# A change to a kernel

A Trainium2 kernel in raw Bass. Each change is traced through the code before it is run; then its result is given, and at the end why.

## The inputs

From the reference program:

~~~python
D_MODEL = 1024
BATCH = 1
SEQ = 256
DEPTH = 2
D_FF = 2816
NORM_EPS = 1e-6
N_BRANCH = 4
GDN_HEADS = 4
GDN_DK = 64
GDN_DV = 64
GDN_CONV = 4
GDN_CHUNK = 64
S5_GROUPS = 16
S5_GROUP_WIDTH = 16
S5_STATE = 64
S5_WIDTH = S5_GROUPS * S5_GROUP_WIDTH
LRU_WIDTH = 256
LRU_BLOCKS = 4
LRU_BLOCK_WIDTH = LRU_WIDTH // LRU_BLOCKS
LRU_CONV = 4
LRU_C = 8.0
RET_HEADS = 4
RET_DK = 64
RET_DV = 64
RET_CHUNK = 128
ROPE_BASE = 10000.0
BRANCH_WIDTH = 256
IN_SPLITS = (
    GDN_HEADS * (2 * GDN_DK + GDN_DV),
    GDN_HEADS * GDN_DV,
    GDN_HEADS,
    GDN_HEADS,
    S5_WIDTH,
    LRU_WIDTH,
    LRU_WIDTH,
    RET_HEADS * RET_DK,
    RET_HEADS * RET_DK,
    RET_HEADS * RET_DV,
    RET_HEADS * RET_DV,
    N_BRANCH * D_MODEL,
)
N_IN = sum(IN_SPLITS)
kernel_name = "hybrid_gdn_s5_rglru_retnet_macaron"
F32 = jnp.float32
~~~

The reference program's inputs, by name, type and shape:

~~~text
x: float32 [1, 256, 1024]
positions: int32 [1, 256]
ffn1_norm: float32 [2, 1024]
ffn1_w_gate: float32 [2, 1024, 2816]
ffn1_w_up: float32 [2, 1024, 2816]
ffn1_w_down: float32 [2, 2816, 1024]
mix_norm: float32 [2, 1024]
w_in: float32 [2, 1024, 6920]
gdn_conv_w: float32 [2, 4, 768]
gdn_a_log: float32 [2, 4]
gdn_dt_bias: float32 [2, 4]
gdn_norm_w: float32 [2, 64]
s5_lambda_re: float32 [2, 16, 64]
s5_lambda_im: float32 [2, 16, 64]
s5_b_re: float32 [2, 16, 64, 16]
s5_b_im: float32 [2, 16, 64, 16]
s5_c_re: float32 [2, 16, 16, 64]
s5_c_im: float32 [2, 16, 16, 64]
s5_d: float32 [2, 16, 16]
s5_log_dt: float32 [2, 16]
s5_w_glu: float32 [2, 256, 256]
s5_b_glu: float32 [2, 256]
lru_conv_w: float32 [2, 4, 256]
lru_conv_b: float32 [2, 256]
lru_w_a: float32 [2, 4, 64, 64]
lru_b_a: float32 [2, 256]
lru_w_i: float32 [2, 4, 64, 64]
lru_b_i: float32 [2, 256]
lru_lambda: float32 [2, 256]
ret_norm_w: float32 [2, 256]
w_branch: float32 [2, 4, 256, 1024]
w_out: float32 [2, 1024, 1024]
ffn2_norm: float32 [2, 1024]
ffn2_w_gate: float32 [2, 1024, 2816]
ffn2_w_up: float32 [2, 1024, 2816]
ffn2_w_down: float32 [2, 2816, 1024]
final_norm: float32 [1024]
~~~

## The kernel

This version passes the check below. Parts that the changes do not touch are left out, as marked.

~~~python
import math
import numpy as np
import concourse.bass as bass
from concourse import mybir
from contextlib import ExitStack
F32 = mybir.dt.float32
F32R = mybir.dt.float32r
ALU = mybir.AluOpType
ACT = mybir.ActivationFunctionType
P = 128
SEQ, DM, DFF, DEPTH = 256, 1024, 2816, 2
KD = DM // P
MF = DFF // P
NB = 4
NH, DH = 4, 64
NCH = SEQ // 64
NST = 8
EPS = 1e-6
RAW_SLOTS = 3
SLOTS = 4
SLOT = 1024
LEVELS = 6
GELU_C = math.sqrt(2.0 / math.pi)
TWO_PI = 2.0 * math.pi
ROUND = 12582912.0
GRID = 384.0
PI_C = [float(np.float32(x)) for x in (6.28125, 0.0019350051879882812, 3.0199159819567e-07)]
PI_SAFE = 3.1415925
SIN_SCALE = 6.283185
PCOLS = {}
_at = 0
for _name, _n in [("n1", 8), ("nm", 8), ("n2", 8), ("gconv", 24), ("dtb", 1), ("alog", 1), ("gnorm", 1),
                  ("lre", 8), ("lim", 8), ("ldt", 8), ("s5d", 2), ("bglu", 2), ("lconv", 8), ("lcb", 2),
                  ("lba", 2), ("lbi", 2), ("lam", 2), ("rnorm", 2), ("sbr", 256), ("sbi", 256),
                  ("scr", 256), ("sci", 256), ("wglu", 512), ("wa", 256), ("wi", 256)]:
    PCOLS[_name] = (_at, _at + _n)
    _at += _n
NPAR = _at
# ... lines 39 to 46 stand in the diff
EARLY = CCOLS["bo"][0]
PROJ = ["ba", "qkv0", "qkv1", "qkv2", "lx", "ly", "su", "z", "rq", "rk", "rg", "rv"]
SLAB = 53152
DOWN_K = [(0, 8), (8, 15), (15, 22)]
def _pieces():
    out = []
    def pair(name):
        out.extend([(f"{name}.0", 8, None), (f"{name}.1", 8, name)])
    def first_two(a, b):
        out.extend((f"{name}.{o}", 8, name if o else None) for o in range(2) for name in (a, b))
    def ffn(f):
        first_two(f"gu{f}_0", f"gu{f}_1")
        for m in range(2, MF):
            pair(f"gu{f}_{m}")
        for j in range(4):
            for o in range(2):
                for n, (a, b) in enumerate(DOWN_K):
                    if j == 3:
                        unit = f"dn{f}_3{'ab'[o]}" if n == 2 else None
                    else:
                        unit = f"dn{f}_{j}" if (o, n) == (1, 2) else None
                    out.append((f"dn{f}_{j}.{3 * o + n}", b - a, unit))
    ffn(1)
    for name in PROJ:
        if name == "ba":
# ... lines 72 to 84 left out
NP = len(PIECES)
PIECE_INDEX = {name: i for i, (name, _, _) in enumerate(PIECES)}
UNIT_PIECES = {}
for _i, (_name, _, _) in enumerate(PIECES):
    UNIT_PIECES.setdefault(_name.split(".")[0], []).append(_i)
# ... lines 90 to 93 left out
for _name, _n, _ in STREAM:
    PIECE_AT[_name] = _at
    _at += P * P * _n
BY_POOL = [i for i, (_n, _, _) in enumerate(PIECES)
           if _n.startswith("mg") or _n in [f"g{_k}.1" for _k in range(11, 16)] + ["gu1_0.0", "wo0.0", "wo1.0"]]
# ... lines 99 to 103 left out
LEVEL_UNITS = [()] + [("xy",)] * (LEVELS - 2) + [("ty",)]
SIDE = ([("lr", "act"), ("li", "act"), ("l2q", "act"), ("l2k", "act"), ("rowt", "act"), ("eb", "act"),
         ("ktr", "dve"), ("vtr", "dve")]
        + [(n, "dve") for n in ("gb0", "gb1", "kk0", "bb0", "kk1", "bb1", "qk0", "qk1")]
        + [u for lv in range(LEVELS) for u in
# ... lines 109 to 117 left out
class Now:
    layer = 0
class Units:
    def __init__(self, order, banks):
        self.order, self.banks = [(layer, name, engine) for layer in range(DEPTH) for name, engine in order], banks
        self.index = {(layer, name): i for i, (layer, name, _) in enumerate(self.order)}
        self.names = {name for name, _ in order}
    def at(self, name):
        return self.index[Now.layer, name]
# ... lines 127 to 131 left out
        return sum(1 for _, _, engine in self.order[:i + 1] if engine == self.order[i][2])
# ... lines 133 to 137 left out
PER_LAYER = {"xf": 3 * (KD - 1), "xh": 3 * KD, "hh": 2 * MF, "hidden": 2 * MF, "squares": 15, "sums": 3, "rms": 3, "inv_rms": 3, "normed_dve": 3 * KD // 2, "normed_pool": 3 * KD // 2, "lowc": 2 * LEVELS, "sum_high": KD, "summed": KD, "merged": KD, "s5s": NST, "s5x": NST, "s5y": NST, "pool": NST}
def trunk(nc, weights, params, consts, positions, x_in, y_out):
    ctx = ExitStack()
    with ctx:
# ... lines 142 to 144 left out
        def sb(name, cols, dt=F32, over=None, skip=0):
            if over is None:
# ... lines 147 to 149 left out
            else:
                place[name] = place[over] + skip
            return nc.alloc_sbuf_tensor_at(name, [P, cols], dt, offset=base + 4 * place[name])
        def two(name, n=2, t=SEQ, dt=F32, over=None, skip=0):
            return sb(name, n * t, dt, over, skip)[:].rearrange("p (k t) -> p k t", k=n)
# ... lines 155 to 160 left out
        xh = two("xh", KD, dt=F32R)
        wide = sb("wide", 32 * SEQ)[:].rearrange("p (k t) -> p k t", k=32)
        hh = two("hh", MF, dt=F32R, over="wide")
# ... lines 164 to 174 left out
        brh = sb("brh", 8 * SEQ, F32R, over="flat8")[:].rearrange("p (n k t) -> p n k t", n=NB, k=2)
# ... lines 176 to 178 left out
        hl = two("hl", MF, dt=F32R, over="big")
        def mats(i):
            return big[:, i * 8 * P:i * 8 * P + 4 * P].rearrange("p (h t j c) -> p h t j c", h=2, t=2, j=2)
        dec, attn, low, mt = (mats(i) for i in (0, 1, 2, 5))
        mxy = big[:, 24 * P:32 * P].rearrange("p (h c) -> p h c", h=2)
        mx, my = (big[:, 24 * P:32 * P].rearrange("p (h n t j c) -> p h n t j c", h=2, n=2, t=2, j=2)[:, :, n] for n in range(2))
        chunks = [slice(0, 64), slice(64, P)]
        lowc = dec
        flat = lambda m: m.rearrange("p h t j c -> p h (t j c)")
        kbe, kdec, vb = (qkvp[:, 2 * i:2 * i + 2, 3:] for i in range(3))
        uu = big[:, 22 * SEQ:24 * SEQ].rearrange("p (k t) -> p k t", k=2)
        wT = big[:, 8 * SEQ:10 * SEQ].rearrange("p (k t) -> p k t", k=2)
        state = big[:, 10 * SEQ:11 * SEQ].rearrange("p (t c) -> p t c", t=2)
        egb, qdec = two("egb"), two("qdec")
        rows, rowT = two("rows", 1)[:, 0, :], two("rowT", 2, P)
        tmpA, tmpB, tmpC, tmpD, tmpE, tmpF = (two("tmp" + c) for c in "ABCDEF")
        brl = [two("brl0", dt=F32R, over="qkv"), two("brl1", dt=F32R, over="qkv", skip=2 * SEQ),
               two("brl2", dt=F32R, over="egb"), two("brl3", dt=F32R, over="qkv", skip=4 * SEQ)]
        small = sb("small", 176)
        ropec, ropes = two("ropec", 1)[:, 0, :], two("ropes", 1)[:, 0, :]
        mx_sq = big[:, 32 * P:40 * P].rearrange("p (k t) -> p k t", k=4)
        turns_a, turns_b = flat8, ret
        squared = flat8
        s5n = lxp[:, :, 3:]
        go = ly
        scm = big[:, 16 * SEQ:16 * SEQ + 4 * 384].rearrange("p (h c) -> p h c", h=4)
        psum = [ctx.enter_context(nc.psum_tensor(f"bank{i}", [P, 512], F32)) for i in range(8)]
        main = Units(MAIN, psum[0:4])
        side = Units(SIDE, psum[4:7])
# ... lines 208 to 214 stand in the diff
        def S(name):
            if name in once:
                return once[name]
            if (Now.layer, name) not in per_layer:
                per_layer[Now.layer, name] = nc.alloc_semaphore(f"{name}_{Now.layer}")
            return per_layer[Now.layer, name]
        def since(name, n):
            return once[name], Now.layer * PER_LAYER[name] + n
        def par_(name, a=0, b=None):
            lo, hi = PCOLS[name]
            return par[:, lo + a:(lo + b if b is not None else hi)]
        def cst_(name, a=0, b=None):
            lo, hi = CCOLS[name]
            return cst[:, lo + a:(lo + b if b is not None else hi)]
        def of_chunk(ap, n):
            return ap.rearrange("p k (j n c) -> p k j n c", j=2, n=2)[:, :, :, n, :]
        def of_chunk_bank(unit):
            return side.bank(unit)[:, 0:256].rearrange("p (k j c) -> p k j c", k=2, j=2)
        def halves(ap, n=2):
            return ap.rearrange("p (k t) -> p k t", k=n)
# ... lines 235 to 240 stand in the diff
            sm[n] = small[:, 8 * i:8 * i + 8]
        eps_col, scratch, quarter_col = small[:, 150:151], small[:, 149:150], small[:, 148:149]
        rms_col, inv_rms = small[:, 172:174], small[:, 174:176]
        one_col = cst_("one")
        nega = small[:, 151:152]
        gnh = small[:, 152:153]
        rnh = small[:, 154:156]
        hba, hbi, hbg = small[:, 156:158], small[:, 158:160], small[:, 160:162]
        sp4, ly_, ls_, ls2, lq = (small[:, 162 + 2 * i:164 + 2 * i] for i in range(5))
        parts = [i for i, (_, _, unit) in enumerate(PIECES) if unit is None]
        def numbered(i):
            return PIECES[i % NP]
        def piece_used(i):
            layer, unit = i // NP, numbered(i)[2]
            if unit:
                return once["main"], main.index[layer, unit] + 1
            return once["part"], layer * len(parts) + parts.index(i % NP) + 1
        def low_ready(i):
            name, mine = ("low_pool", BY_POOL) if i % NP in BY_POOL else ("low_dve", BY_DVE)
            return once[name], i // NP * len(mine) + mine.index(i % NP) + 1
        def slot(ring, i):
            s0 = (i % (RAW_SLOTS if ring is raw else SLOTS)) * SLOT
            return ring[:, s0:s0 + P * numbered(i)[1]]
        def piece_at(name):
            return Now.layer * NP + PIECE_INDEX[name]
        def last_piece(unit):
            return Now.layer * NP + UNIT_PIECES[unit][-1]
        def weight_piece(i):
            name, n, _ = numbered(i)
            at = PIECE_AT[name]
            layer = (i // NP - (i % NP < RAW_SLOTS)) % DEPTH
            return weights[layer, at:at + P * P * n].rearrange("(p n) -> p n", p=P)
        def layer_params(layer):
            return params[(layer - 1) % DEPTH]
# ... lines 275 to 279 left out
        def sync_first(sp):
            sp.dma_start(ropec.bitcast(mybir.dt.int32), positions).then_inc(once["small_loads"], 16)
            sp.dma_start(cst[:, 0:EARLY], consts[:, 0:EARLY]).then_inc(once["small_loads"], 16)
            sp.dma_start(x, x_in).then_inc(once["x_load"], 16)
# ... lines 284 to 287 left out
            sp.dma_start(cst[:, EARLY:], consts[:, EARLY:]).then_inc(once["tables_load"], 16)
# ... lines 289 to 294 left out
        def vector_first(dve):
            n = [0]
            def link(ins):
                n[0] += 1
                ins.then_inc(once["pre_dve"], 1)
                dve.wait_ge(once["pre_dve"], n[0])
            ang, t, r = tmpA[:, 0, :], tmpB, tmpC
            dve.wait_ge(once["small_loads"], 32)
            link(nc.vector.tensor_copy(ang, ropec.bitcast(mybir.dt.int32)))
            link(nc.vector.tensor_scalar(ang, ang, cst_("freq"), None, ALU.mult))
# ... lines 305 to 307 left out
            link(nc.vector.scalar_tensor_tensor(r, t, -PI_C[0], over(ang, 2), ALU.mult, ALU.add))
# ... lines 309 to 311 left out
            nc.vector.tensor_scalar(r, r, PI_SAFE, -PI_SAFE, ALU.min, ALU.max).then_inc(once["remainders"], 1)
# ... lines 313 to 318 left out
        def scalar_first(act):
            act.wait_ge(once["x_load"], 16)
            for j in range(2):
                nc.scalar.activation(squared[:, 4 * j:4 * j + 4, :], x[:, 4 * j:4 * j + 4, :], ACT.Square).then_inc(once["squares_in"], 1)
            act.wait_ge(once["remainders"], 1)
# ... lines 324 to 331 left out
        def tensor_first(pe):
            pe.wait_ge(once["small_loads"], 32)
# ... lines 334 to 338 left out
        def sync_layer(sp):
            for i in range(max(Now.layer * NP, RAW_SLOTS), (Now.layer + 1) * NP):
                sp.wait_ge(*low_ready(i - RAW_SLOTS))
                sp.dma_start(slot(raw, i), weight_piece(i)).then_inc(once[f"raw{i % RAW_SLOTS}"], 16)
                if Now.layer + 1 < DEPTH and i == piece_at("dn2_0.0"):
# ... lines 344 to 346 left out
                    Now.layer += 1
                    sp.dma_start(par[:], layer_params(Now.layer)).then_inc(S("par"), 16)
                    Now.layer -= 1
        def tensor_layer(pe):
# ... lines 351 to 369 left out
            def keep_busy(n, bank=4):
                for _ in range(n):
                    mm(psum[bank][:, 0:P], ident, ident, start=True, stop=True)
# ... lines 373 to 382 left out
            def inverse_norms(norm):
                ps = main_bank(f"inv{norm}")
                for j in range(2):
                    last = mm(ps[:, j * P:(j + 1) * P], inv_rms[:, j:j + 1].to_broadcast([P, P]), ident, start=True, stop=True)
# ... lines 387 to 414 left out
            def ffn(f, which, which_after):
                first_two([f"gu{f}_0", f"gu{f}_1"], lambda k: norm_tile(which, k), 10 if f == 1 and Now.layer == 0 else 7)
# ... lines 417 to 437 left out
            if Now.layer:
# ... lines 439 to 452 left out
            pe.wait_ge(once["tables_load"], 16)
# ... lines 454 to 462 left out
            for unit, q0, ev in (("l2q", 0, 1), ("l2k", 2, 2)):
                pe.wait_ge(S("qk_sq"), ev)
                ps = side_bank(unit)
                for t in range(2):
                    last = mm(ps[:, t * SEQ:(t + 1) * SEQ], bo, mx_sq[:, q0 + t, :], start=True, stop=True)
# ... lines 468 to 471 left out
            for j in range(2):
                last = nc.tensor.transpose(ps[:, j * P:(j + 1) * P], rows[:, j * P:(j + 1) * P], ident)
# ... lines 474 to 486 left out
            for t in range(2):
                for hp in range(2):
                    h = 2 * t + hp
                    last = mm(ps[64 * hp:64 * hp + 64, t * SEQ:(t + 1) * SEQ], ident[0:32, h:h + 1].to_broadcast([32, 64]), rows[0:32], start=True, stop=True)
# ... lines 491 to 493 left out
            for unit, q0 in (("ktr", 2), ("vtr", 4)):
                ps = side_bank(unit)
                for j in range(2):
                    for t in range(2):
                        last = nc.tensor.transpose(ps[:, j * 256 + t * P:j * 256 + (t + 1) * P], qkv[:, q0 + t, j * P:(j + 1) * P], ident)
                last.then_inc(S("side"), 1)
            def over_all(unit, row, hp):
                ps = side_bank(unit)
                for t in range(2):
                    h = 2 * t + hp
                    for n, r in enumerate(chunks):
                        last = mm(halves(ps[r, t * P:(t + 1) * P]), ident[row:row + 32, row + h:row + h + 1].to_broadcast([32, 64]),
# ... lines 506 to 527 left out
            gate(3)
            def s5_in(s):
                ps = side_bank(f"pq{s}")
                r, c = slice(32 * (s % 4), 32 * (s % 4) + 32), (s // 4) * P
                mm(ps[:, 0:SEQ], par_("sbr", c, c + P)[r], su[r, s // 4, :], start=True, stop=True)
                mm(ps[:, SEQ:512], par_("sbi", c, c + P)[r], su[r, s // 4, :], start=True, stop=True).then_inc(S("side"), 1)
            def s5_out(s):
                pe.wait_ge(*since("s5x", s + 1))
                q = 32 * (s % 4)
                o = ybank[q:q + 32, (s // 4) * SEQ:(s // 4 + 1) * SEQ]
                xs = (tmpE, tmpF)[s % 2]
                mm(o, par_("scr", s * 32, s * 32 + 32), xs[:, 0, :], start=True, stop=False, tile_position=(0, q))
                mm(o, par_("sci", s * 32, s * 32 + 32), xs[:, 1, :], start=False, stop=True, tile_position=(0, q)).then_inc(S("s5y"), 1)
            pe.wait_ge(S("main_act"), main.taken("su"))
            for lv in range(LEVELS):
                for hp in range(2):
                    if lv == 0:
                        pe.wait_ge(S("y_first"), hp + 1)
                    else:
                        pe.wait_ge(*since("lowc", 2 * lv + hp + 1))
                    if lv == 1:
                        pe.wait_ge(S("side_act"), side.taken(f"t{hp}_0"))
                    if lv > 1:
                        pe.wait_ge(S("side_dve"), side.taken(f"xy{hp}_{lv - 1}"))
                    ps = side_bank(f"t{hp}_{lv}")
# ... lines 553 to 559 stand in the diff
                    if lv:
                        pe.wait_ge(S("side_act"), side.taken(f"t{hp}_{lv}"))
                    for n in LEVEL_UNITS[lv]:
                        ps = side_bank(f"{n}{hp}_{lv}")
                        for o, a, b in ((0, my, mt), (256, mt, my)) if n == "xy" else ((256, mt, my),):
                            for i in range(4):
                                t, j = i // 2, i % 2
                                for r in chunks:
                                    last = mm(ps[r, o + i * 64:o + (i + 1) * 64], a[r, hp, t, j, :], b[r, hp, t, j, :], start=True, stop=True)
                        last.then_inc(S("side"), 1)
                if lv < 4:
                    s5_in(2 * lv)
                    s5_in(2 * lv + 1)
                if 0 < lv < 5:
                    s5_out(2 * lv - 2)
                    s5_out(2 * lv - 1)
                if lv == 4:
                    pe.wait_ge(S("main_act"), main.taken("rv"))
                    for unit, src in (("rotq", rq), ("rotk", rk)):
                        ps = side_bank(unit)
                        for t in range(2):
                            last = mm(ps[:, t * SEQ:(t + 1) * SEQ], cst_("perm"), src[:, t, :], start=True, stop=True)
                        last.then_inc(S("side"), 1)
            gate(10)
            pe.wait_ge(S("side_dve"), side.taken(f"ty1_{LEVELS - 1}"))
            ps = side_bank("u")
            for h in range(NH):
                t, hp = h // 2, h % 2
                for j in range(2):
                    o = j * 256 + h * DH
                    for r in chunks:
                        last = mm(ps[r, o:o + DH], my[r, hp, t, j, :], vb[r, j, h * DH:(h + 1) * DH], start=True, stop=True)
            last.then_inc(S("side"), 1)
            for n, r in enumerate(chunks):
                ps = side_bank(f"w{n}")
                for i in range(4):
                    t, j = i // 2, i % 2
                    for hp in range(2):
                        h = 2 * t + hp
                        last = mm(ps[64 * hp:64 * hp + 64, i * 64:(i + 1) * 64], kbe[r, j, h * DH:(h + 1) * DH], my[r, hp, t, j, :], start=True, stop=True)
# ... lines 600 to 628 left out
            def means(unit, src):
                ps = side_bank(unit)
                for t in range(2):
                    last = mm(ps[:, t * SEQ:(t + 1) * SEQ], bo, src[:, t, :], start=True, stop=True)
# ... lines 633 to 703 left out
        def scalar_layer(act):
            A = nc.scalar.activation
            chain = [0]
            def link(ins):
                chain[0] += 1
                ins.then_inc(S("act"), 1)
                act.wait_ge(S("act"), chain[0])
            split = highs
            def split_to(n):
                for i in range(split[0], min(n, DEPTH * NP)):
# ... lines 714 to 716 left out
                    A(slot(whi, i), slot(raw, i), ACT.Copy).then_inc(once["high"], 1)
                split[0] = max(split[0], n)
            def ahead(unit):
                split_to(last_piece(unit) + 3)
            def squares(which):
                name = ("dn1_", "wo", "dn2_")[which]
                for unit, tiles in ((f"{name}0", slice(0, 2)), (f"{name}1", slice(2, 4)), (f"{name}2", slice(4, 6)),
                                    (f"{name}3a", slice(6, 7)), (f"{name}3b", slice(7, 8))):
                    if tiles.start == 6:
                        split_to(last_piece(f"{name}3"))
                    else:
                        ahead(unit.rstrip("b"))
                    if tiles.start == 7:
                        A(scratch, eps_col, ACT.Sqrt)
                    act.wait_ge(S("main_dve"), main.taken(unit))
                    A(squared[:, tiles, :], x[:, tiles, :], ACT.Square).then_inc(S("squares"), 1)
            def high_inputs(norm, which):
                for k in range(KD):
                    if k < KD - 1:
                        act.wait_ge(*since("xf", which * (KD - 1) + k + 1))
                    else:
                        act.wait_ge(S("main_dve"), main.taken(f"inv{norm}"))
                    A(xh[:, k, :], flat8[:, k, :], ACT.Copy).then_inc(S("xh"), 1)
                    if k % 4 == 3:
                        split_to(split[0] + 1)
            def high_merged():
                for k in range(KD):
# ... lines 744 to 749 stand in the diff
                    last = A(rms_col[:, j:j + 1], sum_banks[j][:, 0:1], ACT.Sqrt, bias=eps_col, scale=1.0 / DM)
                last.then_inc(S("rms"), 1)
            def high_hidden(f, m):
                act.wait_ge(S("main_dve"), main.taken(f"gu{f}_{m}"))
                A(hh[:, m, :], tmpC[:, m % 2, :], ACT.Copy).then_inc(S("hh"), 1)
            def silus(f, ms):
                for m in ms:
                    ahead(f"gu{f}_{m}")
                    act.wait_ge(S("main"), main.ready(f"gu{f}_{m}"))
                    if m >= 2:
                        act.wait_ge(S("main_dve"), main.taken(f"gu{f}_{m - 2}"))
                    A(tmpB[:, m % 2, :], main.bank(f"gu{f}_{m}")[:, 0:SEQ], ACT.Silu).then_inc(S(f"silu{f}"), 1)
                    if m:
                        high_hidden(f, m - 1)
                if m == MF - 1:
                    high_hidden(f, m)
            split_to(Now.layer * NP + 2)
            high_inputs("1", 0)
            act.wait_ge(S("par"), 16)
            A(sm["dt"], par_("ldt"), ACT.Exp)
            A(nega, par_("alog"), ACT.Exp)
            link(A(lq, par_("lam"), ACT.Abs))
            A(ly_, lq, ACT.Exp, scale=-1.0).then_inc(S("pexp"), 1)
            act.wait_ge(S("pmul"), 1)
            A(sm["mag"], sm["lrdt"], ACT.Exp).then_inc(S("pexp"), 1)
            silus(1, range(0, 4))
            act.wait_ge(S("pang"), 1)
            A(sm["sn"], sm["r1"], ACT.Sin)
            A(sm["cs"], sm["r2"], ACT.Sin).then_inc(S("psin"), 1)
            silus(1, range(4, MF))
            split_to(piece_at("dn1_0.2") + 1)
            act.wait_ge(S("turns"), 1)
            A(sinE, turns_b, ACT.Sin, scale=SIN_SCALE).then_inc(S("tables"), 1)
            split_to(piece_at("dn1_0.4") + 1)
            act.wait_ge(S("tables"), 1)
            A(turns_b, turns_b, ACT.Abs).then_inc(S("tables"), 1)
# ... lines 786 to 791 stand in the diff
            split_to(piece_at("qkv1.0") + 1)
            act.wait_ge(S("main"), main.ready("ba"))
            A(tmpB[:, 0, :], main.bank("ba")[:, 0:SEQ], ACT.Identity, bias=par_("dtb")).then_inc(S("main_act"), 1)
            act.wait_ge(S("main_act"), main.taken("ba"))
            link(A(tmpF[:, 0, :], tmpB[:, 0, :], ACT.Abs))
            split_to(piece_at("qkv1.1") + 1)
            link(A(tmpF[:, 0, :], tmpF[:, 0, :], ACT.Exp, scale=-1.0))
            split_to(piece_at("qkv2.0") + 1)
            A(tmpF[:, 1, :], tmpF[:, 0, :], ACT.Ln, bias=1.0).then_inc(S("ln1p"), 1)
            A(tmpB[:, 1, :], tmpB[:, 0, :], ACT.Tanh, scale=0.5).then_inc(S("ln1p"), 1)
            def first_taps(i):
                act.wait_ge(S("main_act"), main.taken(f"qkv{i}"))
                for t in (2 * i, 2 * i + 1):
                    last = A(qkv[:, t, :], qkvp[:, t, 0:SEQ], ACT.Identity, scale=par_("gconv", t, t + 1))
                last.then_inc(S("taps"), 1)
            for i in range(3):
                ahead(f"qkv{i}")
                act.wait_ge(S("main"), main.ready(f"qkv{i}"))
                A(qkvp[:, 2 * i:2 * i + 2, 3:], halves(main.bank(f"qkv{i}")[:]), ACT.Identity).then_inc(S("main_act"), 1)
                if i:
                    first_taps(i - 1)
            act.wait_ge(S("gc"), 1)
            A(tmpF[:, 0, :], tmpC[:, 0, :], ACT.Exp)
            for n in range(NCH):
                c = slice(64 * n, 64 * n + 64)
# ... lines 817 to 877 left out
            A(brh[:, 2], griffin, ACT.Copy).then_inc(S("branch_high"), 1)
            ahead("g1")
            for hp in range(2):
                act.wait_ge(S("side_dve"), side.taken(f"gb{hp}"))
                A(flat(dec)[:, hp, :], flat(dec)[:, hp, :], ACT.Exp).then_inc(S("dec"), 1)
# ... lines 883 to 885 left out
            for lv in range(LEVELS):
                for hp in range(2):
                    act.wait_ge(S("side"), side.ready(f"t{hp}_{lv}"))
                    A(flat(mt if lv else mx)[:, hp, :], side.bank(f"t{hp}_{lv}")[:, 0:256], ACT.Identity).then_inc(S("side_act"), 1)
# ... lines 890 to 922 left out
            act.wait_ge(S("side"), side.ready("rv2"))
            A(tmpC, halves(side.bank("rv2")[:]), ACT.Sqrt, bias=eps_col).then_inc(S("side_act"), 1)
            act.wait_ge(S("s5_done"), 1)
            A(brh[:, 1], tmpF, ACT.Copy).then_inc(S("branch_high"), 1)
            gate(13)
            ahead("g14")
            gate(14)
            gate(15)
            high_merged()
            squares(1)
            rms(1)
            high_inputs("2", 2)
            silus(2, range(MF))
            squares(2)
            rms(2)
        def pool_layer(pool):
            tt = nc.gpsimd.tensor_tensor
            def low_parts(names):
                for i in [Now.layer * NP + i for i in BY_POOL if PIECES[i][0].split(".")[0] in names]:
                    pool.wait_ge(once["high"], i + 1)
                    tt(slot(wlo, i), slot(raw, i), r32(slot(whi, i)), ALU.subtract).then_inc(S("low_pool"), 1)
            def low_inputs(which):
                for k in range(1, KD, 2):
                    pool.wait_ge(*since("xh", which * KD + k + 1))
                    tt(xl[:, k, :], flat8[:, k, :], r32(xh[:, k, :]), ALU.subtract).then_inc(S("normed_pool"), 1)
            def low_branch(n, src):
                pool.wait_ge(S("branch_high"), {2: 1, 1: 2}[n])
                tt(brl[n], src, r32(brh[:, n]), ALU.subtract).then_inc(S(f"branch{n}"), 1)
            def level_blocks(lv):
                for hp in range(2):
                    if lv == 0:
                        pool.wait_ge(S("side_dve"), side.taken(f"qk{hp}"))
                    elif lv == 1:
                        pool.wait_ge(S("y_first"), hp + 1)
# ... lines 957 to 963 stand in the diff
                if s >= 1:
                    pool.wait_ge(*since("s5x", s))
                if s >= 2:
                    pool.wait_ge(*since("s5y", s - 1))
                tt(xs, ss, over(cosE[:, s, :], 2), ALU.mult)
                tt(s5n, ss, over(sinE[:, s, :], 2), ALU.mult).then_inc(S("pool"), 1)
                pool.wait_ge(*since("pool", s + 1))
                tt(xs[:, 0, :], xs[:, 0, :], s5n[:, 1, :], ALU.subtract)
                tt(xs[:, 1, :], xs[:, 1, :], s5n[:, 0, :], ALU.add).then_inc(S("s5x"), 1)
            def add_squares(which):
                for k in range(1, KD - 1):
                    pool.wait_ge(*since("squares", which * 5 + (k // 2 + 1 if k < 6 else 4)))
                    tt(squared[:, 0, :], squared[:, 0, :], squared[:, k, :], ALU.add).then_inc(S("sq_step" if k < KD - 2 else "sq_added"), 1)
                    if k < KD - 2:
                        pool.wait_ge(S("sq_step"), which * (KD - 3) + k)
            low_parts(["gu1_0"])
            low_inputs(0)
# ... lines 981 to 991 stand in the diff
                    level_blocks(lv + 1)
                if lv + 2 == LEVELS:
                    pool.wait_ge(*since("lowc", 2 * LEVELS))
                    nc.gpsimd.memset(state, 0.0).then_inc(S("state_zero"), 1)
                if lv < 4:
                    s5_back(2 * lv)
                    s5_back(2 * lv + 1)
            low_parts(["g11", "g12", "g13"])
            pool.wait_ge(S("side_dve"), side.taken("su2"))
            low_branch(2, griffin)
            low_parts(["g14", "g15"])
            low_branch(1, tmpF)
            low_parts([f"mg{m}" for m in range(KD)] + ["wo0", "wo1"])
            add_squares(1)
            low_inputs(2)
            add_squares(2)
        def vector_layer(dve):
            V = nc.vector
            chain = [0]
            def link(ins):
                chain[0] += 1
                ins.then_inc(S("dve"), 1)
                dve.wait_ge(S("dve"), chain[0])
            split = lows
            def split_to(n):
# ... lines 1017 to 1029 left out
            def normed(norm, which, wname):
                dve.wait_ge(S("main"), main.ready(f"inv{norm}"))
                ps = main.bank(f"inv{norm}")
                for k in range(KD):
                    last = V.scalar_tensor_tensor(flat8[:, k, :], x[:, k, :], par_(wname, k, k + 1), ps[:, 0:SEQ], ALU.mult, ALU.mult)
                    last.then_inc(*((S("xf"), 1) if k < KD - 1 else (S("main_dve"), 1)))
                    if (which, k) == (0, 2):
                        split_to(Now.layer * NP + 2)
# ... lines 1038 to 1068 left out
            if Now.layer:
# ... lines 1070 to 1073 left out
            split_to(Now.layer * NP + 3)
            lre, lim = par_("lre"), par_("lim")
            dve.wait_ge(S("par"), 16)
            one = cst_("one").to_broadcast([P, SEQ])
            V.tensor_tensor_scan(tmpF[:, 0, :], one, one, -1.0, ALU.mult, ALU.add).then_inc(S("tokens"), 1)
# ... lines 1079 to 1187 left out
            for n in range(NCH):
                c = slice(64 * n, 64 * n + 64)
                last = V.tensor_tensor_scan(tmpC[:, 0, c], cst_("one").to_broadcast([P, 64]), tmpC[:, 1, c], 0.0, ALU.mult, ALU.add)
# ... lines 1191 to 1257 left out
            V.scalar_tensor_tensor(qkv[:, 0:2, :], qkv[:, 0:2, :], 0.5 * DH ** -0.5, mx_sq[:, 0:2, :], ALU.mult, ALU.mult)
            V.scalar_tensor_tensor(qkv[:, 2:4, :], qkv[:, 2:4, :], 0.5, mx_sq[:, 2:4, :], ALU.mult, ALU.mult).then_inc(S("k_normed"), 1)
            dve.wait_ge(S("k_normed"), 1)
            dve.wait_ge(S("gelu_t"), 1)
            link(V.scalar_tensor_tensor(tmpD, tmpD, 1.0, ly, ALU.add, ALU.mult))
            V.scalar_tensor_tensor(griffin, tmpF, 0.5, tmpD, ALU.mult, ALU.mult).then_inc(S("griffin"), 1)
            ahead("g0")
            dve.wait_ge(S("side_act"), side.taken("eb"))
            V.tensor_tensor(qdec, qkv[:, 0:2, :], egb, ALU.mult).then_inc(S("dve_q"), 1)
            dve.wait_ge(S("side"), side.ready("ktr"))
            dve.wait_ge(S("side_act"), side.taken("rowt"))
            def cols(r, j):
                return rowT[:, j, 32 * r:32 * r + 4].unsqueeze(2).to_broadcast([P, 4, DH])
            def heads(ap):
                return ap.rearrange("p (h d) -> p h d", h=4)
            for j in range(2):
                ps = side.bank("ktr")[:, j * 256:(j + 1) * 256]
                V.tensor_tensor(heads(kbe[:, j, :]), heads(ps), cols(2, j), ALU.mult)
                last = V.tensor_tensor(heads(kdec[:, j, :]), heads(ps), cols(3, j), ALU.mult)
            last.then_inc(S("side_dve"), 1)
            dve.wait_ge(S("side"), side.ready("vtr"))
            for j in range(2):
                ps = side.bank("vtr")[:, j * 256:(j + 1) * 256]
                last = V.scalar_tensor_tensor(heads(vb[:, j, :]), heads(ps), 0.5, cols(1, j), ALU.mult, ALU.mult)
            last.then_inc(S("side_dve"), 1)
            def branch(n, src):
# ... lines 1284 to 1290 stand in the diff
                for t in range(2):
                    for j in range(2):
                        o = (t * 2 + j) * 64
                        h = 2 * t + hp
                        last = V.tensor_scalar(dec[:, hp, t, j, :], ps[:, o:o + 64], rowT[:, j, h:h + 1], 0.0, ALU.subtract, ALU.min)
                last.then_inc(S("side_dve"), 1)
# ... lines 1297 to 1303 stand in the diff
                dve.wait_ge(S("side"), side.ready(f"bb{hp}"))
                V.tensor_tensor(flat(low)[:, hp, :], side.bank(f"bb{hp}")[:, 0:256], flat(low)[:, hp, :], ALU.mult).then_inc(S("side_dve"), 1)
            ahead("g2")
            for hp in range(2):
                dve.wait_ge(S("side"), side.ready(f"qk{hp}"))
                V.tensor_tensor(flat(attn)[:, hp, :], side.bank(f"qk{hp}")[:, 0:256], flat(dec)[:, hp, :], ALU.mult).then_inc(S("side_dve"), 1)
            def s5_state(s):
                ps = halves(side.bank(f"pq{s}")[:])
                dve.wait_ge(S("side"), side.ready(f"pq{s}"))
                if s:
                    dve.wait_ge(*since("s5s", s))
                link(V.tensor_tensor(tmpA, ps, over(cosE[:, s, :], 2), ALU.mult))
                link(V.tensor_tensor(ps, ps, over(sinE[:, s, :], 2), ALU.mult))
                link(V.tensor_tensor(tmpA[:, 0, :], tmpA[:, 0, :], ps[:, 1, :], ALU.add))
                link(V.tensor_tensor(ps[:, 0, :], tmpA[:, 1, :], ps[:, 0, :], ALU.subtract))
                ss = (tmpC, tmpD)[s % 2]
                if s >= 2:
                    dve.wait_ge(*since("s5x", s - 1))
                mag = sm["mag"][:, s:s + 1].to_broadcast([P, SEQ])
                V.tensor_tensor_scan(ss[:, 1, :], mag, ps[:, 0, :], 0.0, ALU.mult, ALU.add).then_inc(S("side_dve"), 1)
                V.tensor_tensor_scan(ss[:, 0, :], mag, tmpA[:, 0, :], 0.0, ALU.mult, ALU.add).then_inc(S("s5s"), 1)
            dve.wait_ge(S("tables"), 2)
            ahead("g3")
            for lv in range(LEVELS):
                for hp in range(2):
                    split_to(last_piece(f"g{4 + lv}") + 2 + hp)
# ... lines 1330 to 1337 left out
                if lv == 4:
                    dve.wait_ge(*since("s5s", NST))
                    for i, (unit, src) in enumerate((("rotq", rq), ("rotk", rk))):
# ... lines 1341 to 1343 left out
                        V.tensor_tensor(tmpA, halves(side.bank(unit)[:]), over(ropes, 2), ALU.mult).then_inc(S("side_dve"), 1)
                        link(V.tensor_tensor(src, src, over(ropec, 2), ALU.mult))
# ... lines 1346 to 1373 left out
            def masked(h):
                dve.wait_ge(S("side"), side.ready(f"sc{h}"))
                mask = cst_("rmask", SEQ * h, SEQ * (h + 1))
# ... lines 1377 to 1460 left out
        def tensor_last(pe):
            pe.wait_ge(*since("inv_rms", 3))
            for j in range(2):
                last = nc.tensor.matmul(psum[2][:, j * P:(j + 1) * P], inv_rms[:, j:j + 1].to_broadcast([P, P]), ident, start=True, stop=True)
            last.then_inc(once["fin_pe"], 1)
        def vector_last(dve):
            dve.wait_ge(once["fin_pe"], 1)
            for k in range(KD):
                nc.vector.scalar_tensor_tensor(ret[:, k, :], x[:, k, :], cst_("fnorm", k, k + 1), psum[2][:, 0:SEQ], ALU.mult, ALU.mult).then_inc(once["fin_dve"], 1)
# ... lines 1470 to 1474 left out
        with nc.Block() as block:
            @block.sync
            def _(sp):
                Now.layer = 0
                sync_first(sp)
                for Now.layer in range(DEPTH):
# ... lines 1481 to 1483 left out
            def _(pool):
                pool_first(pool)
                for Now.layer in range(DEPTH):
                    pool_layer(pool)
            @block.vector
            def _(dve):
                vector_first(dve)
                for Now.layer in range(DEPTH):
# ... lines 1492 to 1494 left out
            def _(act):
                scalar_first(act)
                for Now.layer in range(DEPTH):
                    scalar_layer(act)
            @block.tensor
            def _(pe):
                tensor_first(pe)
                for Now.layer in range(DEPTH):
                    tensor_layer(pe)
                tensor_last(pe)
def _weight_pieces(a, l):
# ... lines 1506 to 1512 left out
    for f in (1, 2):
        g, u, d = (tiles(a[f"ffn{f}_{n}"][l]) for n in ("w_gate", "w_up", "w_down"))
        for m in range(MF):
            pair(f"gu{f}_{m}", np.stack([g[:, m], u[:, m]], axis=1))
# ... lines 1517 to 1521 left out
    offs = np.cumsum([0, 768, 256, 4, 4, 256, 256, 256, 256, 256, 256, 256, 4096])
    col = {n: w[:, offs[i]:offs[i + 1]] for i, n in enumerate(["qkv", "z", "b", "a", "su", "lx", "ly", "rq", "rk", "rv", "rg", "g"])}
    ba = np.zeros((DM, P), np.float32)
# ... lines 1525 to 1544 left out
def _weight_stream(a, l):
    this, after = _weight_pieces(a, l), _weight_pieces(a, (l + 1) % DEPTH)
    out = [(this if i < len(PIECES) - RAW_SLOTS else after)[n] for i, (n, _, _) in enumerate(STREAM)]
    return np.concatenate([np.ascontiguousarray(w).reshape(-1) for w in out])
def _params(a, l):
    p = np.zeros((P, NPAR), np.float32)
    def put(name, v):
        lo, hi = PCOLS[name]
        p[:, lo:hi] = v.reshape(P, hi - lo)
    feat = lambda v: v.reshape(-1, P).T
    put("n1", feat(a["ffn1_norm"][l]))
    put("nm", feat(a["mix_norm"][l]))
    put("n2", feat(a["ffn2_norm"][l]))
    put("gconv", feat(a["gdn_conv_w"][l]))
# ... lines 1559 to 1561 left out
    put("gnorm", np.concatenate([a["gdn_norm_w"][l]] * 2))
    put("lre", feat(a["s5_lambda_re"][l]))
    put("lim", feat(a["s5_lambda_im"][l]))
    put("ldt", feat(np.repeat(a["s5_log_dt"][l], 64)))
    put("s5d", feat(a["s5_d"][l]))
    put("bglu", feat(a["s5_b_glu"][l]))
    put("lconv", feat(a["lru_conv_w"][l]))
    put("lcb", feat(a["lru_conv_b"][l]))
    put("lba", feat(a["lru_b_a"][l]))
    put("lbi", feat(a["lru_b_i"][l]))
    put("lam", feat(a["lru_lambda"][l]))
    put("rnorm", feat(a["ret_norm_w"][l]))
    for name, b in (("sbr", a["s5_b_re"][l]), ("sbi", a["s5_b_im"][l])):
        w = np.zeros((P, 2, P), np.float32)
        for g in range(16):
            w[16 * (g % 8):16 * (g % 8) + 16, g // 8, 64 * (g % 2):64 * (g % 2) + 64] = b[g].T
        put(name, w)
    for name, c in (("scr", a["s5_c_re"][l]), ("sci", a["s5_c_im"][l])):
        w = np.zeros((P, NST, 32), np.float32)
        for g in range(16):
            w[64 * (g % 2):64 * (g % 2) + 64, g // 2, 16 * (g % 2):16 * (g % 2) + 16] = c[g].T
        put(name, w)
    put("wglu", a["s5_w_glu"][l].reshape(2, P, 256).transpose(1, 0, 2))
    for name, b in (("wa", a["lru_w_a"][l]), ("wi", a["lru_w_i"][l])):
        w = np.zeros((P, 2, P), np.float32)
        for n in range(4):
            r = 64 * (n % 2)
            w[r:r + 64, n // 2, r:r + 64] = b[n]
        put(name, w)
    return p
def _constants(fnorm):
    c = np.zeros((P, NCST), np.float32)
    def put(name, v):
        lo, hi = CCOLS[name]
        c[:, lo:hi] = np.asarray(v, np.float64).reshape(P, hi - lo)
    i = np.arange(P)
# ... lines 1598 to 1608 stand in the diff
    for r in range(P):
        if r % 64 < 32:
            perm[r + 32, r] = -1.0
        else:
            perm[r - 32, r] = 1.0
    put("perm", perm)
    rmask = np.zeros((P, 4, SEQ))
    for h in range(4):
        lg = np.log1p(-np.exp2(-5.0 - h))
        m, q = i[:, None], np.arange(SEQ)[None]
        rmask[:, h] = np.where(q >= m, np.exp(np.maximum(q - m, 0) * lg), 0.0) * DH ** -0.5
    put("rmask", rmask)
    put("freq", (10000.0 ** (-(i % 32) / 32.0)))
    lo, hi = CCOLS["fnorm"]
    c[:, lo:hi] = fnorm.reshape(KD, P).T
    return c
def kernel(**inputs):
    import concourse.bacc as _bacc
    from concourse import mybir as _mybir
    from concourse.bass_utils import run_bass_kernel_spmd as _run
    a = {k: np.asarray(v) for k, v in inputs.items()}
    arrays = {
        "weights": np.stack([_weight_stream(a, l) for l in range(DEPTH)]),
        "params": np.stack([_params(a, (l + 1) % DEPTH) for l in range(DEPTH)]),
        "consts": _constants(a["final_norm"]),
        "positions": np.ascontiguousarray(np.broadcast_to(a["positions"].reshape(1, SEQ), (P, SEQ))),
        "x_in": np.ascontiguousarray(a["x"].reshape(SEQ, KD, P).transpose(2, 1, 0)),
# ... lines 1636 to 1642 left out
~~~

## The check

Each version is built for the chip and then run in the instruction-level simulator with its race detector on. The run must end, and the outputs must be finite and agree with the reference within bounds. A version can fail by a data race, a semaphore race, a deadlock, NaN or inf, wrong values, a read of memory that it has not written, or a refusal by the build. The simulator fills memory that was never written with NaN and refuses most reads of bytes that still belong to an earlier tile. The race detector takes semaphore waits and drains, with what follows from them, as order. Queue order serves between TensorE's matmuls and transposes, except in the row-tile case below; on another engine it does not order a compute instruction's write after an earlier compute instruction's read, whatever the distance. It also counts as data races, when nothing orders them, two engines on one PSUM bank and 32-partition quadrant, reads included; two matmuls from different row tiles of one tiling mode into one bank and quadrant; and two Pool instructions in which different Q7 cores both read or both write the same 16 partitions, the cores being counted from each operand's start partition. A wait on an engine's compute instruction covers its earlier compute instructions. Most reads of SBUF or PSUM bytes last written under another tensor's name are refused, padding included.

## Change 1, to the kernel above

~~~diff
--- before.py
+++ after.py
@@ -39,8 +39,8 @@
 NORMS = PCOLS["gconv"][0]
 CCOLS = {}
 _at = 0
-for _name, _n in [("ident", 128), ("one", 1), ("freq", 1), ("fnorm", 8), ("bo", 128), ("incl", 64), ("chunk_ident", 64),
-                  ("lev", 64 * LEVELS), ("perm", 128), ("rmask", 4 * 256)]:
+for _name, _n in [("ident", 128), ("one", 1), ("freq", 1), ("fnorm", 8), ("bo", 128), ("incl", 128),
+                  ("lev", 128 * LEVELS), ("perm", 128), ("rmask", 4 * 256)]:
     CCOLS[_name] = (_at, _at + _n)
     _at += _n
 NCST = _at
@@ -208,7 +208,7 @@
         ybank = psum[7]
         sum_banks = psum[6:8]
         once = {n: nc.alloc_semaphore(n) for n in (
-            "small_loads", "x_load", "tables_load", "pre_dve", "remainders",
+            "small_loads", "masks", "x_load", "tables_load", "pre_dve", "remainders",
             "squares_in", "squares_added", "sums_in", "rms_in", "inv_in", "pre_act", "pre_pool", "fin_dve", "fin_pe", "stored",
             "raw0", "raw1", "raw2", "high", "low_dve", "low_pool", "part", "main", "main_dve", "main_act", "side", "side_dve", "side_act", *PER_LAYER)}
         per_layer = {}
@@ -235,6 +235,8 @@
         def over(ap, n):
             return ap.unsqueeze(1).to_broadcast([P, n, ap.shape[-1]])
         ident, bo = cst_("ident"), cst_("bo")
+        lev = cst_("lev").rearrange("p (l c) -> p l c", l=LEVELS)
+        incl, chunk_ident = cst_("incl")[:, 0:64], cst_("incl")[:, 64:P]
         sm = {}
         for i, n in enumerate(["dt", "lrdt", "th", "mag", "n1", "r1", "r2", "sn", "cs", "ai", "nr", "den", "cre",
                                "cim", "ph", "phl", "t1", "t2"]):
@@ -553,7 +555,7 @@
                     for i in range(4):
                         t, j = i // 2, i % 2
                         for r in chunks:
-                            a, b = (my[r, hp, t, j, :], cst_("chunk_ident")[r]) if lv == 0 else (lowc[r, hp, t, j, :], mx[r, hp, t, j, :])
+                            a, b = (my[r, hp, t, j, :], ident[r, r]) if lv == 0 else (lowc[r, hp, t, j, :], mx[r, hp, t, j, :])
                             last = mm(ps[r, i * 64:(i + 1) * 64], a, b, start=True, stop=True)
                     last.then_inc(S("side"), 1)
                     half(f"g{4 + lv}", hp)
@@ -744,6 +746,13 @@
                     split_to(last_piece(f"mg{k}") + 5)
                     act.wait_ge(*since("summed", k + 1))
                     A(xh[:, k, :], merged(k), ACT.Copy).then_inc(S("sum_high"), 1)
+            def stack_masks():
+                act.wait_ge(once["tables_load"], 16)
+                A(lev[64:P, :, 0:64], lev[64:P, :, 64:P], ACT.Copy).then_inc(once["masks"], 1)
+                A(incl[64:P], chunk_ident[64:P], ACT.Copy).then_inc(once["masks"], 1)
+                act.wait_ge(once["masks"], 2)
+                A(chunk_ident[0:64], ident[0:64, 0:64], ACT.Copy).then_inc(once["masks"], 1)
+                A(chunk_ident[64:P], ident[64:P, 64:P], ACT.Copy).then_inc(once["masks"], 1)
             def rms(which):
                 act.wait_ge(*since("sums", which + 1))
                 for j in range(2):
@@ -786,6 +795,8 @@
             split_to(piece_at("dn1_0.5") + 1)
             act.wait_ge(S("tables"), 2)
             A(cosE, turns_b, ACT.Sin, scale=-SIN_SCALE, bias=quarter_col).then_inc(S("tables"), 1)
+            if not Now.layer:
+                stack_masks()
             squares(0)
             rms(0)
             high_inputs("m", 1)
@@ -957,7 +968,7 @@
                     else:
                         pool.wait_ge(S("side"), side.ready(f"t{hp}_{lv - 1}"))
                     tt(lowc[:, hp].rearrange("p t j c -> p (t j) c"), low[:, hp].rearrange("p t j c -> p (t j) c"),
-                       over(cst_("lev", lv * 64, (lv + 1) * 64), 4), ALU.mult).then_inc(S("lowc"), 1)
+                       over(lev[:, lv, 0:64], 4), ALU.mult).then_inc(S("lowc"), 1)
             def s5_back(s):
                 ss, xs = (tmpC, tmpD)[s % 2], (tmpE, tmpF)[s % 2]
                 pool.wait_ge(*since("s5s", s + 1))
@@ -981,11 +992,11 @@
             add_squares(0)
             low_inputs(1)
             low_parts(PROJ + [f"g{i}" for i in range(4)])
-            pool.wait_ge(once["tables_load"], 16)
+            pool.wait_ge(once["masks"], 4)
             level_blocks(0)
             for hp in range(2):
                 pool.wait_ge(*since("lowc", hp + 1))
-                tt(my[:, hp].rearrange("p t j c -> p (t j) c"), over(cst_("chunk_ident"), 4), lowc[:, hp].rearrange("p t j c -> p (t j) c"),
+                tt(my[:, hp].rearrange("p t j c -> p (t j) c"), over(chunk_ident, 4), lowc[:, hp].rearrange("p t j c -> p (t j) c"),
                    ALU.subtract).then_inc(S("y_first"), 1)
             for lv in range(LEVELS):
                 if lv + 1 < LEVELS:
@@ -1284,7 +1295,7 @@
                 link(V.tensor_copy(brh[:, n], src))
                 V.tensor_tensor(brl[n], src, r32(brh[:, n]), ALU.subtract).then_inc(S(f"branch{n}"), 1)
             ahead("g1")
-            dve.wait_ge(once["tables_load"], 16)
+            dve.wait_ge(once["masks"], 4)
             for hp in range(2):
                 ps = side.bank(f"gb{hp}")
                 dve.wait_ge(S("side"), side.ready(f"gb{hp}"))
@@ -1297,7 +1308,7 @@
             tj = lambda m, hp: m[:, hp].rearrange("p t j c -> p (t j) c")
             for hp in range(2):
                 dve.wait_ge(S("dec"), hp + 1)
-                link(V.tensor_tensor(tj(dec, hp), tj(dec, hp), over(cst_("incl"), 4), ALU.mult))
+                link(V.tensor_tensor(tj(dec, hp), tj(dec, hp), over(incl, 4), ALU.mult))
                 dve.wait_ge(S("side"), side.ready(f"kk{hp}"))
                 V.tensor_tensor(flat(low)[:, hp, :], side.bank(f"kk{hp}")[:, 0:256], flat(dec)[:, hp, :], ALU.mult).then_inc(S("side_dve"), 1)
                 dve.wait_ge(S("side_dve"), side.taken(f"kk{hp}"))
@@ -1598,11 +1609,10 @@
     put("ident", np.eye(P))
     put("one", np.ones(P))
     put("bo", (i[:, None] // 64 == i[None] // 64) / 64.0)
-    m, cc = i[:, None] % 64, np.arange(64)[None]
-    put("incl", m <= cc)
-    put("chunk_ident", m == cc)
+    put("incl", (i[:, None] // 64 == i[None] // 64) & (i[:, None] <= i[None]))
     lev = []
     for s in (1, 2, 4, 8, 16, 32):
+        m, cc = i[:, None], i[None]
         lev.append((m // (2 * s) == cc // (2 * s)) & (m % (2 * s) < s) & (cc % (2 * s) >= s))
     put("lev", np.stack(lev, axis=1))
     perm = np.zeros((P, P))
~~~

### Trace

1. The hunks, in order.
 - Constant table: `chunk_ident` (64) leaves, `incl` becomes 128 wide, `lev` becomes 128*6.
 - Semaphores: a new `masks` in `once`.
 - Views: `lev` as [128, 6, 128], `incl` as columns 0:64 of its table, `chunk_ident` as columns 64:128 of the same table.
 - TensorE level 0: the moving operand becomes `ident[r, r]`.
 - ScalarE: a new `stack_masks()` with four Copies and two waits, called in layer 0 before `squares(0)`.
 - Pool: `lev[:, lv, 0:64]`, `chunk_ident`, and a wait on `masks` 4 in place of `tables_load` 16.
 - VectorE: the same exchange of waits, and `incl` in the mask product.
 - Host: `incl` and `lev` become block-diagonal 128 x 128 tables.

2. Column arithmetic. `EARLY` is 128+1+1+8 = 138, as before. `bo` is 138:266, `incl` 266:394, `lev` 394:1162, `perm` 1162:1290, `rmask` 1290:2314. The old total is 138+128+64+64+384+128+1024 = 1930. The growth is 384 columns, or 1536 bytes per partition. Both DMAs slice at `EARLY`, so `cst[:, EARLY:]` still covers everything from `bo` on. `_constants` sizes its array from `NCST`.

3. Does the growth still fit? `SLAB = 53152` fp32 columns is 212608 bytes. The Trainium skill's page on SBUF gives about 208 KiB usable, so the slab stands only a few hundred bytes under it and cannot grow by 1536. Whether the slab had 384 free columns depends on the allocations and overlays, of which many are in the left-out lines around 142 to 176. Printed sizes such as `wide` 8192, `xh` 2048 and six tmps of 512 do not give a total, since several large tensors have unseen places. No overflow follows from the printed lines. The question stays open as a risk.

4. Host values. `incl` is (same 64-block) and row <= column. Row 5, column 9 gives 1. Row 70, column 75 gives 1, and row 70, column 9 gives 0 because the blocks differ. The old stacked value for row 70, column 11 was 6 <= 11, true, and it must come from column 64+11 = 75. `lev` for s=1: row 64, column 65 has 32 == 32, 64%2=0<1, 65%2=1>=1, hence 1; the old local pair (0, 1) was also 1. For s=8, row 80 (local 16) and column 90 (local 26) have 5 == 5, 0<8 and 10>=8, hence 1; locally 1 == 1 gives the same. For s=32, row 127 has 63 < 32 false, hence 0, as locally. Every 2s divides 64, so the lower diagonal block equals the old mask. `np.stack(lev, axis=1)` is [128, 6, 128], matching `"p (l c) -> p l c"`. The later `rmask` loop sets its own `m`, so moving the `m, cc` line breaks nothing.

5. The four Copies.
 - Copy 1: `lev[64:P, :, 0:64]` from `lev[64:P, :, 64:P]`, both [64, 6, 64]. Source and destination are disjoint in every level.
 - Copy 2: `incl[64:P]` (columns 266:330) from `chunk_ident[64:P]` (330:394). This moves the lower triangle to the stacked place.
 - Copy 3: `chunk_ident[0:64]` from `ident[0:64, 0:64]`. It replaces zeros by the identity.
 - Copy 4: `chunk_ident[64:P]` from `ident[64:P, 64:P]`, which is the local identity for partitions 64..127.

 All operands are fp32 in SBUF on ScalarE. Input and output keep the same partitions, starting at 0 or 64, and dim 0 steps one row. The Trainium skill's page on ScalarE lists copy among the cheap functions in every table set, so no wrong table is met. The upper rows of `incl` and `lev` come straight from the DMA.

6. Does Copy 4 overwrite what Copy 2 still reads? Copies 1 and 2 each increment `masks`. Then `act.wait_ge(once["masks"], 2)` stands before Copy 3. The only increments before that wait are these two, so value 2 means both are complete. The write after read is ordered by a wait. Copies 3 and 4 write different partitions and read only `ident`, so nothing is needed between them.

7. Are the sources loaded for ScalarE? `act.wait_ge(once["tables_load"], 16)` covers the second DMA of `cst`, whose bytes Copies 1 and 2 read and all four Copies overwrite. `ident` comes from the earlier DMA, counted in `small_loads`. ScalarE waits `remainders` 1 in `scalar_first`; VectorE issues that increment after `dve.wait_ge(once["small_loads"], 32)`. Both small loads are complete at 32, so `ident` is ordered through that chain, and nothing rests on DMA order.

8. Can `masks` be met by other increments? It is incremented four times, only under `if not Now.layer`, always by ScalarE. Readers wait for 4, the full count; in layer 1 it still holds 4. No clear and no second use is shown, so neither a semaphore race nor a wait short of its value appears.

9. Can the ScalarE wait stall the kernel? It comes after all `silus(1, ...)` and the table work in layer 0. The `tables_load` DMA is issued in `sync_first`, before `sync_layer` issues pieces from `RAW_SLOTS` = 3 on. ScalarE has already used many later pieces, so that DMA was issued long before. Pool and VectorE wait for `masks` only at `level_blocks(0)` and before the `gb` units, both in the mixer. `stack_masks` precedes `squares(0)`, and the mixer's normalisation needs that first, so no cycle passes through the new waits.

10. Pool and VectorE reads. Pool waits `masks` 4, then reads `lev[:, 0, 0:64]`, and `chunk_ident` for `y_first`; for lv=5 it reads columns 0:64 of the last block. `over(...)` gives [128, 4, 64], matching the `(t j)` view. VectorE reads `incl` after the same wait. The removed `tables_load` waits are replaced through ScalarE's own wait on it, so later reads of `rmask` by VectorE are ordered too. Nobody writes these columns after the fourth increment.

11. TensorE level 0. For r = 0:64 the operand is `ident[0:64, 0:64]`; for 64:128 it is `ident[64:128, 64:128]`. Each is a 64 x 64 identity on the same partitions as `my[r, ...]`, just as the old `cst_("chunk_ident")[r]`. `pe.wait_ge(once["small_loads"], 32)` covers it, and ScalarE only reads `ident`. Start partitions and output slices are unchanged, so bank and row tile traffic is as before. The transposed `my` lands in `mx` with the right values.

12. Weighing. The riskiest new access is Copy 4's overwrite of the triangle that Copy 2 reads, closed by `act.wait_ge(once["masks"], 2)`. Next is the read of `ident`, closed by the `remainders` chain. Values, counts and operand rules hold in every traced case. The one remaining doubt is 1536 more bytes in a slab whose total is not printed; if it overflowed, the build would refuse. No printed line shows that, so the forecast is a pass.

Verdict before the run: it passes the check (chance of passing: 84 in 100).

### Result

The version passed the check. It also gave the right result on a Trainium2 chip.

## Why change 1 passed

A near version failed with a data race:

~~~text
RaceCondition: Serialization hazard (Pool instruction with Q7 core 4 reading SBUF partitions 64-79 then Pool instruction with Q7 core 0 reading SBUF partitions 64-79): the earlier instruction is Pool instruction #25 and engine Pool is only synchronized with Pool instructions through #21 when the current instruction issues; two Q7 cores both reading, or both writing, the same 16 SBUF partitions at the same time can corrupt data and hang the Pool engine (seen on trn2 hardware). Make the Pool engine wait for the earlier instruction's completion before it issues the current one.
Earlier instruction:
[cut]
~~~

From that version to this one (the hunks that bear on the fault; one other is left out):

~~~diff
--- before.py
+++ after.py
@@ -747,4 +747,11 @@
                     act.wait_ge(*since("summed", k + 1))
                     A(xh[:, k, :], merged(k), ACT.Copy).then_inc(S("sum_high"), 1)
+            def stack_masks():
+                act.wait_ge(once["tables_load"], 16)
+                A(lev[64:P, :, 0:64], lev[64:P, :, 64:P], ACT.Copy).then_inc(once["masks"], 1)
+                A(incl[64:P], chunk_ident[64:P], ACT.Copy).then_inc(once["masks"], 1)
+                act.wait_ge(once["masks"], 2)
+                A(chunk_ident[0:64], ident[0:64, 0:64], ACT.Copy).then_inc(once["masks"], 1)
+                A(chunk_ident[64:P], ident[64:P, 64:P], ACT.Copy).then_inc(once["masks"], 1)
             def rms(which):
                 act.wait_ge(*since("sums", which + 1))
@@ -789,4 +796,6 @@
             act.wait_ge(S("tables"), 2)
             A(cosE, turns_b, ACT.Sin, scale=-SIN_SCALE, bias=quarter_col).then_inc(S("tables"), 1)
+            if not Now.layer:
+                stack_masks()
             squares(0)
             rms(0)
@@ -951,14 +960,4 @@
                 pool.wait_ge(S("branch_high"), {2: 1, 1: 2}[n])
                 tt(brl[n], src, r32(brh[:, n]), ALU.subtract).then_inc(S(f"branch{n}"), 1)
-            def stack_masks():
-                copy = nc.gpsimd.tensor_copy
-                pool.wait_ge(once["small_loads"], 32)
-                pool.wait_ge(once["tables_load"], 16)
-                copy(lev[64:P, :, 0:64], lev[64:P, :, 64:P]).then_inc(once["masks"], 1)
-                copy(incl[64:P], chunk_ident[64:P]).then_inc(once["masks"], 1)
-                pool.wait_ge(once["masks"], 2)
-                copy(chunk_ident[0:64], ident[0:64, 0:64]).then_inc(once["masks"], 1)
-                copy(chunk_ident[64:P], ident[64:P, 64:P]).then_inc(once["masks"], 1)
-                pool.wait_ge(once["masks"], 4)
             def level_blocks(lv):
                 for hp in range(2):
@@ -994,6 +993,5 @@
             low_inputs(1)
             low_parts(PROJ + [f"g{i}" for i in range(4)])
-            if not Now.layer:
-                stack_masks()
+            pool.wait_ge(once["masks"], 4)
             level_blocks(0)
             for hp in range(2):
~~~

The easiest place to break is the engine that makes the 64-partition copies. In `stack_masks` they are ScalarE activations, as in `A(lev[64:P, :, 0:64], lev[64:P, :, 64:P], ACT.Copy)`, so no Q7 core touches them. Pool only waits, with `pool.wait_ge(once["masks"], 4)`, and its printed `tensor_tensor` operands all start at partition 0, so core k keeps the same partitions; `pool_first` is left out.

In the near version Pool ran `copy(lev[64:P, :, 0:64], lev[64:P, :, 64:P])`. Counted from the start partition 64, core 0 reads partitions 64-79, where core 4 reads them in a full 128-partition Pool instruction. The waits ahead of the copy, on `small_loads` and `tables_load`, say nothing of Pool's own earlier work. The message states the rule: Pool must wait for the earlier instruction, yet it was synchronized only through #21 when #25 mattered. The pair is likely the last subtraction of `low_inputs(1)` and the first copy, since `BY_POOL` holds none of the pieces that `low_parts(PROJ + ...)` names there.

On ScalarE the rest holds too. `tables_load` 16 covers the masks, the `remainders` chain covers `ident`, and `masks` 2 stands before Copy 4 overwrites what Copy 2 read.

The trace in hindsight. The forecast was right. Steps 5 to 7 decided it: operand placement, the wait for `masks` 2, and the `remainders` chain. The gap is that no step asks why ScalarE rather than Pool makes copies starting at partition 64; step 12 ranks Copy 4's overwrite as the riskiest, which is a real hazard but not the one the near run shows. Step 5 is false in "moves the lower triangle": `i[:, None] <= i[None]` keeps row <= column, the upper triangle of the lower block. The other numbers recount correctly: 1930 to 2314 columns and 1536 bytes more. The pass settles step 3's doubt about space, which rested on left-out allocations; step 7 also rests on `small_loads` having only the printed increments.

To carry over. When a change adds copies on part of the partitions, check the engine: on Pool, count the Q7 cores from each operand's start partition and look for a wait on Pool's own earlier full-height instructions.
